# A change to a kernel

A Trainium2 kernel in raw Bass. Each change is traced through the code before it is run; then its result is given, and at the end why.

## The inputs

From the reference program:

~~~python
D_MODEL = 1024
BATCH = 1
SEQ = 256
DEPTH = 2
GROUP_WIDTH = D_MODEL // 2
D_MIX = 3 * GROUP_WIDTH
ATTN_HEADS = 4
ATTN_HEAD_DIM = GROUP_WIDTH // (2 * ATTN_HEADS)
Q_BLOCK = 128
SSD_HEAD_DIM = 64
SSD_HEADS = GROUP_WIDTH // SSD_HEAD_DIM
SSD_GROUPS = 2
SSD_STATE = 128
SSD_CONV = 4
SSD_CHUNK = 128
SSD_XBC = GROUP_WIDTH + 2 * SSD_GROUPS * SSD_STATE
SC_WIDTH = GROUP_WIDTH
SC_CONV = 3
D_FF = 2816
N_EXPERTS = 8
TOP_K = 2
D_FF_EXPERT = 3584
MOE_BLOCK = 256
EPS = 1e-6
QK_WIDTH = ATTN_HEADS * 2 * ATTN_HEAD_DIM
IN_WIDTHS = (QK_WIDTH, QK_WIDTH, ATTN_HEADS * 2 * ATTN_HEAD_DIM,
             GROUP_WIDTH, SSD_XBC, SSD_HEADS,
             SC_WIDTH, SC_WIDTH, SC_WIDTH)
IN_COLS = sum(IN_WIDTHS)
IN_SPLITS = tuple(int(v) for v in np.cumsum(IN_WIDTHS)[:-1])
kernel_name = 'hymba_style_diffattn_ssd_shortconv_moe'
~~~

The reference program's inputs, by name, type and shape:

~~~text
x: float32 [1, 256, 1024]
c: float32 [1, 1024]
w_mod: float32 [2, 1024, 6144]
b_mod: float32 [2, 6144]
norm_mix_pre: float32 [2, 1024]
norm_mix_post: float32 [2, 1024]
norm_ffn_pre: float32 [2, 1024]
norm_ffn_post: float32 [2, 1024]
w_in: float32 [2, 1024, 4616]
w_out: float32 [2, 1536, 1024]
lambda_qk: float32 [2, 4, 64]
attn_subln: float32 [2, 128]
ssd_conv_w: float32 [2, 4, 1024]
ssd_conv_b: float32 [2, 1024]
ssd_dt_bias: float32 [2, 8]
ssd_a_log: float32 [2, 8]
ssd_d: float32 [2, 8]
ssd_norm: float32 [2, 512]
sconv_w: float32 [2, 3, 512]
ffn_w1: float32 [1, 1024, 2816]
ffn_w3: float32 [1, 1024, 2816]
ffn_w2: float32 [1, 2816, 1024]
moe_router: float32 [1, 1024, 8]
moe_w1: float32 [1, 8, 1024, 3584]
moe_w3: float32 [1, 8, 1024, 3584]
moe_w2: float32 [1, 8, 3584, 1024]
~~~

## The kernel

This version passes the check below. Parts that the changes do not touch are left out, as marked.

~~~python
import math
from contextlib import ExitStack
import concourse.bass as bass
from concourse import mybir
ALU = mybir.AluOpType
ACT = mybir.ActivationFunctionType
AX = mybir.AxisListType
F32 = mybir.dt.float32
F32R = mybir.dt.float32r
I32 = mybir.dt.int32
U32 = mybir.dt.uint32
P = 128
EPS = 1e-6
NEG = -1e30
D = 1024
# ... lines 16 to 24 left out
NE = 8
FE = 3584
KT = D // P
TT = SEQ // P
# ... lines 29 to 40 left out
JOB_SLOTS = NCH * 6
EXTRA = 4
COL_RANK = [NE - 1, 0, 0, 3, 4, 5, 6, 1, 2]
COL_BIG, COL_SMALL, COL_LOOP = 1, 3, 7
NCOL = len(COL_RANK) + EXTRA
# ... lines 46 to 52 stand in the diff
PARTS = 4
NMOD = 6 * PARTS
FIRST_MOD = 2 * PARTS
# ... lines 56 to 58 left out
OUTS = [("xbc", 0), ("xbc", 1), ("xbc", 2), ("xbc", 3), ("q", 0), ("k", 0), ("v", 0), ("v", 1),
# ... lines 60 to 66 left out
BESIDE = {
    0: [("dt", 0)], 2: [("cum", 0)], 5: [("tok", 0)],
# ... lines 69 to 115 left out
    for ch in range(NCH):
        behind = [3, 1 if ch == 0 else 3, 6, 6, 3, 3] if ch < NCH - 1 else [6, 6, 6, 6, 2, 0]
        for (kind, half), n in zip([("w1", 0), ("w1", 1), ("w3", 0), ("w3", 1), ("w2", 0), ("w2", 1)], behind):
# ... lines 119 to 123 left out
GROUP = group()
AT = {slot: g for g, slot in enumerate(GROUP)}
LAST_C = NSMALL * NCH - 1
def steps_at(*steps):
    table = {}
    for g, step in steps:
        table.setdefault(min(g, G_SLOTS - 1), []).append(step)
    return table
def s_at(c):
    return max(AT["S", "w3", c, 1], AT["S", "w2", c - 1, 1] if c else 0)
def b_at(ch):
    return AT["B", "w3", ch, 1] + 3
def sum_at(j):
    return AT["S", "w2", NCH * j + NCH - 1, 1]
def lag(c):
    return 1 if c == LAST_C else 2
def half_order(ch):
    return (1, 0) if ch == NCH - 1 else (0, 1)
# ... lines 142 to 162 stand in the diff
                     (G_SLOTS, ("next", 0)))
def pe_rows(l, i):
    return PE_MODS.get(i, ()) if l == 0 else ()
# ... lines 166 to 269 left out
def build(nc, x, c, w_mod, b_mod, norm_mix_pre, norm_mix_post, norm_ffn_pre, norm_ffn_post,
# ... lines 271 to 275 left out
    def out_slot(l, i):
        kind, half = OUTS[i]
        if kind in TOKEN_MAJOR:
# ... lines 279 to 317 left out
    def job_source(e, kind, ch, half):
# ... lines 319 to 321 left out
        return v[bass.ds(e, 1), :, half * 4:half * 4 + 4, ch * FCH:(ch + 1) * FCH].rearrange("e p t n -> (e p) t n")
    with ExitStack() as ctx:
        def sb(name, shape, dt=F32, stack=ctx):
            return stack.enter_context(nc.sbuf_tensor(name, shape, dt))
        def sem(name):
            return ctx.enter_context(nc.semaphore(name))
# ... lines 328 to 336 left out
        with ExitStack() as routing:
            h_tok = sb("h_tok", [P, TT, D], F32, routing)
# ... lines 339 to 346 stand in the diff
        gate_last = sb("gate_last", [P, D])
        modc = sb("modc", [P, DEPTH, NM])
# ... lines 349 to 353 left out
        ident = sb("ident", [P, P])
# ... lines 355 to 385 left out
        PADU = SCONV - 1
# ... lines 387 to 424 left out
        f_lo = m("f_lo", [P, 2, 2, SEQ], F32R)
        dense.close()
# ... lines 427 to 434 stand in the diff
        a_lo = m("a_lo", [P, 2, 4, P], F32R)
        y_e = m("y_e", [P, D])
# ... lines 437 to 448 left out
        key, place, cap, few, base, step1, step_few, step7 = (m(n, [P, NE]) for n in (
            "key", "place", "cap", "few", "base", "step1", "step_few", "step7"))
        shift = m("shift", [P, NCOL])
# ... lines 452 to 454 left out
        ohk = m("ohk", [P, NCOL, NE])
        pick = m("pick", [P, TT, NCOL, NE])
        epick = m("epick", [P, NCOL, NE])
        larger = epick[:, 0:NE, :]
# ... lines 459 to 464 stand in the diff
        b_sum = xn
        gsel = y_moe[:].rearrange("p t d -> p (t d)")[:, 0:(2 + NSMALL) * TT * P].rearrange(
            "p (j t n) -> p j t n", j=2 + NSMALL, t=TT)
        G_BIG2, G_BIG1, G_SMALL = 0, 1, 2
        njf = m("njf", [P, 1])
        h_rows = nc.dram_tensor("tokens", (SEQ, D), F32, kind="Internal").ap()
        y_rows = nc.dram_tensor("moe_rows", ((NCOL + 1) * P, D), F32, kind="Internal").ap()
        ps = ctx.enter_context(nc.psum_tensor("ps", [P, 8, 512], F32))
        def pair(b):
            return ps[:, b:b + 2, :].rearrange("p b n -> p (b n)")
# ... lines 475 to 481 left out
        def whole_vector(n):
            l, v = n // 6, n % 6
            return 1 + max(k for k, (ll, i) in enumerate(mod_tiles) if (ll, i // PARTS) == (l, v))
        FIN_AT = {fin: n + 1 for n, fin in enumerate((l, i) for name, l, i in SCHED if name == "modfin")}
# ... lines 486 to 495 left out
        SUP, SGATE = 6, 7
        def ahead(job):
            return 0 if isinstance(job, int) else job * JOB_SLOTS + G_SLOTS
# ... lines 499 to 504 stand in the diff
            here = 0 if isinstance(job, int) else job * (2 * JOB_SLOTS) + 2 * G_SLOTS
            return [here + (ND + 2 * i + part + 1) for part in range(2)]
        def columns(part):
            return slice(part * PART, (part + 1) * PART)
# ... lines 509 to 511 left out
        lo_ready = sem("lo_ready")
# ... lines 513 to 615 left out
        stored = sem("stored")
        gsel_ready = sem("gsel_ready")
        tables = sem("tables")
# ... lines 619 to 626 stand in the diff
        block = ctx.enter_context(nc.Block())
        def through(name, l, i):
            return staged_at[name, l, i] + 1
# ... lines 630 to 633 left out
        def col(tile, row):
            return pcol[:, tile * P + row:tile * P + row + 1]
        def cols(tile, row, n):
            return pcol[:, tile * P + row:tile * P + row + n]
# ... lines 638 to 686 left out
        def _(pool):
# ... lines 688 to 715 left out
            def serve_blocks(l, name):
                r = rq(l, name)
                for t in range(TT):
                    pool.wait_ge(xs_ready, block_of(l, name, t))
                    nc.gpsimd.tensor_scalar(msq[:, r, t:t + 1], sumsq[:, r, t:t + 1], 1.0 / D, EPS, ALU.mult, ALU.add)
                    nc.gpsimd.drain()
                    nc.gpsimd.tensor_tensor(rstd[:, r, t:t + 1], msq[:, r, t:t + 1], neghalf[:, 0:1],
# ... lines 723 to 728 stand in the diff
                nc.gpsimd.memset(xn[:, 0, :], 0.0)
                nc.gpsimd.drain()
                for row, n in cleared:
                    pool.dma_start(y_rows[row:row + n, :], xn[0:n, 0, :]).then_inc(rows_cleared, 16)
# ... lines 733 to 756 left out
            pool.dma_start(y_rows[P:2 * P, :], y_e[:]).then_inc(y_kept, 16)
            pool.wait_ge(y_kept, 16)
            nc.gpsimd.drain().then_inc(y_free, 1)
            for j in range(NSMALL - 1):
                row = (COL_SMALL + j + 1) * P
                pool.wait_ge(ssum_out, j + 1)
                pool.dma_start(y_rows[row:row + SMALL, :], s_sum[0:SMALL, :]).then_inc(g_kept, 16)
                pool.wait_ge(g_kept, 16 * (j + 1))
                nc.gpsimd.drain().then_inc(s_free, 1)
            pool.wait_ge(h_kept, 32)
# ... lines 767 to 775 stand in the diff
                pool.wait_ge(xidx_ready, job + 1)
                pool.wait_ge(xt_done, job * 2 + 2)
                nc.gpsimd.tensor_tensor(tick[:], neghalf[:, 0:1], neghalf[:, 0:1], ALU.mult)
# ... lines 779 to 781 left out
                pool.dma_start(y_rows[bass.ds(job * P + (COL_LOOP - 1) * P, P), :], y_e[:]).then_inc(y_kept, 16)
                pool.wait_ge(y_kept, job * 16 + 16)
                nc.gpsimd.tensor_tensor(tick[:], neghalf[:, 0:1], neghalf[:, 0:1], ALU.mult).then_inc(y_free, 1)
            pool.wait_ge(g_kept, 16 * (NSMALL - 1 + TT))
            pool.wait_ge(rows_ready, 1)
            for t in range(TT):
                for k in range(2):
                    pool.indirect_dma_start(y_back[:, t, k, :], None, y_rows[:, :],
# ... lines 790 to 793 left out
        def _(act):
            act.wait_ge(c_landed, 16)
            nc.scalar.activation(c_act[:], c_raw[:], ACT.Silu).then_inc(c_ready, 1)
# ... lines 797 to 807 left out
            for tile, row, src in loads:
                act.dma_start(praw[row:row + src.shape[0], tile, :], src).then_inc(par_landed, 16)
# ... lines 810 to 819 left out
            nc.scalar.copy(mask_r[:], maskT[:]).then_inc(keep_ready, 1)
# ... lines 821 to 830 left out
            def copy_projection(l, i):
                kind, half = OUTS[i]
# ... lines 833 to 835 left out
                if kind == "v":
                    nc.scalar.copy(v_tok[:], ps[:, 0:TT, :]).then_inc(proj_out, 2)
                    return
                if kind == "z":
                    nc.scalar.activation(sz[:], ps[:, 0:TT, :], ACT.Silu).then_inc(proj_out, 2)
                    return
                two = slice(2 * half, 2 * half + 2)
                dst = {"xbc": convT, "q": qT, "k": kT, "gc": gcT, "gb": gbT, "u": uT[:, :, PADU:]}[kind][:, two, :]
                nc.scalar.copy(dst, ps[:, i % 2, :].rearrange("p (j n) -> p j n", j=2)).then_inc(proj_out, 1)
            n_split = 0
            n_mix = 0
            for name, l, i in SCHED:
                if name == "split":
# ... lines 849 to 852 left out
                    nc.scalar.copy(st_hi[k % STAGES][:], ring[:, n % RING, :]).then_inc(hi_ready, 1)
# ... lines 854 to 868 left out
                elif name == "norm":
                    n = 2 * l + i
                    act.wait_ge(mod_ready, FIN_AT[(l, 0) if i == 0 else LAST_FIN[l]])
                    for m in range(2):
                        g = NORM_ACT[m]
                        act.wait_ge(xnT_ready, 4 * n + g + 1)
                        for j in range(2):
                            kt = 2 * g + j
# ... lines 877 to 882 left out
                        for g in (2 * m, 2 * m + 1):
                            if g in NORM_DVE:
                                act.wait_ge(hT_ready, 2 * n + m + 1)
                            nc.scalar.copy(h_hi[:, 2 * g:2 * g + 2, :], hT[:, 2 * g:2 * g + 2, :]).then_inc(hh_ready, 1)
                elif name == "out":
                    copy_projection(l, i)
                elif name == "conv_out":
                    act.wait_ge(conv_acc, 4 * l + i + 1)
                    nc.scalar.activation(convT[:, 2 * i:2 * i + 2, :], cacc[:], ACT.Silu).then_inc(conv_done, 1)
# ... lines 892 to 911 left out
                elif name == "y":
                    if i == 0:
                        act.wait_ge(y_done, 2 * l + 1)
                        nc.scalar.copy(prev[:], ps[:, 5, :]).then_inc(state_ready, 1)
# ... lines 916 to 919 left out
                elif name == "sconv_split":
                    act.wait_ge(sconv_ready, 2 * l + i + 1)
                    nc.scalar.copy(sc_hi[:, 2 * i:2 * i + 2, :], gbT[:, 2 * i:2 * i + 2, :]).then_inc(mixh_ready, 1)
# ... lines 923 to 930 left out
                elif name == "pt_out":
                    n = P * (i % TT + 1)
                    act.wait_ge(pt_done, NU * l + i + 1)
                    nc.scalar.copy(ptT[:, i % 2, 0:n], ps[:, 7, 0:n]).then_inc(pt_ready, 1)
# ... lines 935 to 958 left out
                elif name == "grow":
# ... lines 960 to 962 left out
                    nc.scalar.copy((gate_row if i == 0 else gate_last if l else gate_ffn)[:],
                                   pair(grow_bank(l, i))).then_inc(grow_ready, 1)
                elif name == "post":
                    if (l, i) == (0, 1):
                        act.wait_ge(rows_cleared, 16 * CLEARED)
# ... lines 968 to 973 left out
                elif name == "up":
# ... lines 975 to 977 left out
                    nc.scalar.activation(f_silu[:], ps[:, 0, :].rearrange("p (j n) -> p j n", j=2),
                                         ACT.Silu).then_inc(f_sl, 1)
                elif name == "gate":
                    act.wait_ge(f_ac, i + 1)
                    nc.scalar.copy(f_hi[:, i % 2], f_act[:]).then_inc(f_h, 1)
# ... lines 983 to 987 left out
            def gathered_small(n, bank):
                act.wait_ge(gx_done, n)
                nc.scalar.copy(sx[:, :, 0:SMALL], ps[:, bank, :].rearrange("p (k n) -> p k n", k=KT)).then_inc(gx_hi, 1)
# ... lines 991 to 995 left out
            def split_of(job, i):
# ... lines 997 to 999 left out
                for part in map(columns, range(2)):
                    nc.scalar.copy(jst_hi[i % JSTAGES][:, part], ring[:, n % RING, part]).then_inc(hi_ready, 1)
# ... lines 1002 to 1004 left out
            for g in range(4):
                act.wait_ge(htok_done, g + 1)
                nc.scalar.copy(h_tok[:, g // 2, (g % 2) * 512:(g % 2 + 1) * 512], ps[:, 4 + g % 2, :]).then_inc(htok_h, 1)
# ... lines 1008 to 1014 left out
            def expert(job, first):
                def split(i):
                    split_of(job, i)
                def silu(ch):
                    act.wait_ge(st_used, ahead(job) + (ND + slot_of("w1", ch) + 1))
                    if ch:
                        act.wait_ge(m_ac, job * NCH + ch)
                    nc.scalar.activation(m_silu[:], ps[:, UPB, :], ACT.Silu).then_inc(m_sl, 1)
                def transposed(ch):
                    act.wait_ge(m_tp, job * NCH + (ch + 1))
                    nc.scalar.copy(a_hi[:, ch % 2], ps[:, TPB, :].rearrange("p (k n) -> p k n", k=4)).then_inc(m_th, 1)
# ... lines 1026 to 1029 left out
                if not first:
                    act.wait_ge(st_used, ahead(job) + (ND + 1))
                    act.wait_ge(y_free, job + 1)
                    nc.scalar.copy(y_e[:], pair(YB)).then_inc(ye_out, 1)
# ... lines 1034 to 1057 left out
            for g in range(G_SLOTS):
# ... lines 1059 to 1061 left out
                for part in map(columns, range(2)):
                    nc.scalar.copy(jst_hi[g % JSTAGES][:, part], ring[:, n % RING, part]).then_inc(hi_ready, 1)
                for step, c in GROUP_ACT.get(g, ()):
                    if step == "y0":
                        act.wait_ge(st_used, GD)
                        act.wait_ge(y_free, 1)
                        nc.scalar.copy(y_e[:], pair(YB)).then_inc(ye_out, 1)
                    elif step == "s1":
                        act.wait_ge(st_used, GD + AT["S", "w1", c, 1] + 1)
                        if c:
                            act.wait_ge(s_t1, c)
                        nc.scalar.copy(s_up, ps[:, SUP, :]).then_inc(s_out, 1)
                    elif step == "s3":
                        act.wait_ge(st_used, GD + AT["S", "w3", c, 1] + 1)
                        if c:
                            act.wait_ge(s_tp, c)
                        nc.scalar.copy(s_gate, ps[:, SGATE, :]).then_inc(s_out, 1)
                    elif step == "silu":
                        act.wait_ge(s_ad, c + 1)
                        nc.scalar.activation(s_silu, s_silu, ACT.Silu).then_inc(s_sl, 1)
                    elif step == "hi":
                        act.wait_ge(s_ac, c + 1)
                        if c:
                            act.wait_ge(st_used, GD + AT["S", "w2", c - 1, 1] + 1)
                        nc.scalar.copy(sa[:, :, 0:SMALL], s_act.rearrange("p (k n) -> p k n", n=SMALL)).then_inc(s_th, 1)
                    elif step == "rows":
                        gathered_small(5 + c, SUP)
                    elif step == "raw":
                        act.wait_ge(st_used, GD + sum_at(c) + 1)
                        if c:
                            act.wait_ge(ssum_done, c)
                        nc.scalar.copy(s_raw, pair(YB)).then_inc(sraw_ready, 1)
                    elif step == "sum":
                        act.wait_ge(ssum_done, c + 1)
                        if c:
                            act.wait_ge(s_free, c)
                        nc.scalar.copy(s_sum[0:SMALL, :], pair(YB)[0:SMALL, :]).then_inc(ssum_out, 1)
# ... lines 1099 to 1113 stand in the diff
                expert(job, False)
            act.wait_ge(y_free, n_jobs + 1)
            act.wait_ge(st_used, n_jobs * JOB_SLOTS + (G_SLOTS + ND))
            nc.scalar.copy(y_e[:, 0:512], ps[:, YB, :]).then_inc(ye_half, 1)
            act.wait_ge(sT_done, 1)
            nc.scalar.copy(selT[:].rearrange("p t n -> p (t n)"), ps[:, IDXB, 0:TT * P]).then_inc(sT_ready, 1)
# ... lines 1120 to 1123 left out
        def _(dve):
# ... lines 1125 to 1129 left out
            def raw(a):
                return a.bitcast(F32)
            def norm(l, s):
                n = 2 * l + s
                for m, g in enumerate(NORM_DVE):
                    dve.wait_ge(xnT_ready, 4 * n + g + 1)
                    for j in range(2):
                        kt = 2 * g + j
# ... lines 1138 to 1143 left out
                for g in range(4):
                    k = slice(2 * g, 2 * g + 2)
                    dve.wait_ge(hh_ready, 4 * n + g + 1)
                    nc.vector.tensor_tensor(h_lo[:, k, :], hT[:, k, :], raw(h_hi[:, k, :]), ALU.subtract).then_inc(hl_ready, 1)
# ... lines 1148 to 1172 left out
            for name, l, i in SCHED:
                if name == "split":
# ... lines 1175 to 1178 left out
                    nc.vector.tensor_tensor(ring_lo[:, n % RING, :], ring[:, n % RING, :], raw(st_hi[k % STAGES][:]),
                                            ALU.subtract).then_inc(lo_ready, 1)
                    n_split += 1
                elif name == "mod":
# ... lines 1183 to 1189 left out
                    for k in dve_rows(l, i):
                        kt = KT // PARTS * (i % PARTS) + k
# ... lines 1192 to 1351 left out
                elif name == "sconv_split":
                    two = slice(2 * i, 2 * i + 2)
                    dve.wait_ge(mixh_ready, 6 * l + i + 1)
                    nc.vector.tensor_tensor(sc_lo[:, two, :], gbT[:, two, :], raw(sc_hi[:, two, :]),
                                            ALU.subtract).then_inc(mixl_ready, 1)
# ... lines 1357 to 1409 left out
                elif name == "gate":
# ... lines 1411 to 1418 left out
                    nc.vector.tensor_tensor(f_lo[:, i % 2], f_act[:], raw(f_hi[:, i % 2]), ALU.subtract).then_inc(f_l, 1)
                elif name == "post":
                    if (l, i) == (0, 1):
                        dve.wait_ge(rows_cleared, 16 * CLEARED)
                    post_norm(l, i)
            def split_of(job, i):
                n = NS + i
                for part, count in zip(map(columns, range(2)), parts_of(i, job)):
                    dve.wait_ge(hi_ready, count)
                    nc.vector.tensor_tensor(ring_lo[:, n % RING, part], ring[:, n % RING, part],
                                            raw(jst_hi[i % JSTAGES][:, part]), ALU.subtract).then_inc(lo_ready, 1)
# ... lines 1430 to 1437 left out
            def gathered_lo(job, banks=XB):
                for g in range(2):
                    dve.wait_ge(xh_ready, job * 2 + (g + 1))
                    nc.vector.tensor_tensor(xe_lo[:, 4 * g:4 * g + 4, :],
                                            ps[:, banks[g], :].rearrange("p (k n) -> p k n", k=4),
                                            raw(xe_hi[:, 4 * g:4 * g + 4, :]), ALU.subtract).then_inc(xl_ready, 1)
            def gathered_small(n, bank):
                dve.wait_ge(gx_hi, n)
                nc.vector.tensor_tensor(sx[:, :, SMALL:], ps[:, bank, :].rearrange("p (k n) -> p k n", k=KT),
                                        raw(sx[:, :, 0:SMALL]), ALU.subtract).then_inc(gx_lo, 1)
            def gathered_big(n, x_hi, x_lo):
                for g in range(2):
                    dve.wait_ge(gx_hi, n + g)
                    nc.vector.tensor_tensor(x_lo[:, 4 * g:4 * g + 4, :],
                                            ps[:, XB[g], :].rearrange("p (k n) -> p k n", k=4),
                                            raw(x_hi[:, 4 * g:4 * g + 4, :]), ALU.subtract).then_inc(gx_lo, 1)
# ... lines 1454 to 1479 left out
            def ranks():
                nc.vector.scalar_tensor_tensor(out=key[:], in0=cnts[:], scalar=float(NE), in1=iota[:, 0:NE],
                                               op0=ALU.mult, op1=ALU.subtract)
                nc.vector.drain()
                nc.vector.memset(key[:, 0:1], -float(2 * NE))
# ... lines 1485 to 1490 left out
                for column, r in enumerate(COL_RANK):
                    nc.vector.tensor_scalar(ohk[:, column, :], place[:], float(r), None, ALU.is_equal)
                nc.vector.tensor_scalar(few[:], place[:], float(NE - 1 - NSMALL), None, ALU.is_ge)
                nc.vector.drain()
                nc.vector.tensor_tensor(few[:], few[:], ohk[:, 0, :], ALU.subtract)
                nc.vector.tensor_scalar(base[:], ohk[:, COL_BIG, :], float(P), float(P), ALU.mult, ALU.add)
                nc.vector.drain()
# ... lines 1498 to 1503 stand in the diff
                nc.vector.drain()
                nc.vector.tensor_tensor_scan(ranki[:], ones[:, 0:NE], over[:], 0.0, ALU.mult, ALU.add)
                nc.vector.memset(shift[:], 0.0)
# ... lines 1507 to 1513 stand in the diff
                                                   op0=ALU.is_equal, op1=ALU.mult)
                nc.vector.memset(ejobf[:], 0.0)
                nc.vector.drain()
                nc.vector.tensor_tensor(epick[:], ohk[:], iota[:, 0:NE].unsqueeze(1).to_broadcast([P, NCOL, NE]), ALU.mult)
                nc.vector.tensor_tensor(pick[:, 0, new], ohk[:, new], cap[:].unsqueeze(1).to_broadcast([P, EXTRA, NE]), ALU.mult)
                nc.vector.drain()
                nc.vector.tensor_reduce(ejobf[:, 1:], epick[:, 2:], AX.X, ALU.add)
                nc.vector.tensor_reduce(shift[:, new], pick[:, 0, new], AX.X, ALU.add)
# ... lines 1522 to 1589 left out
            def expert(job, first):
                def split(i):
                    split_of(job, i)
                def product(ch):
                    dve.wait_ge(m_sl, job * NCH + (ch + 1))
                    dve.wait_ge(st_used, ahead(job) + (ND + slot_of("w3", ch) + 1))
                    nc.vector.tensor_tensor(m_act[:, ch % 2, :], m_silu[:], ps[:, GATEB, :], ALU.mult).then_inc(m_ac, 1)
                def transposed(ch):
                    dve.wait_ge(m_th, job * NCH + (ch + 1))
                    nc.vector.tensor_tensor(a_lo[:, ch % 2], ps[:, TPB, :].rearrange("p (k n) -> p k n", k=4), raw(a_hi[:, ch % 2]),
                                            ALU.subtract).then_inc(m_tl, 1)
# ... lines 1601 to 1640 left out
            for g in range(G_SLOTS):
                n = GN + g
                for part, count in zip(map(columns, range(2)), parts_of(JOB_SLOTS + g)):
                    dve.wait_ge(hi_ready, count)
                    nc.vector.tensor_tensor(ring_lo[:, n % RING, part], ring[:, n % RING, part],
                                            raw(jst_hi[g % JSTAGES][:, part]), ALU.subtract).then_inc(lo_ready, 1)
                for step, c in GROUP_DVE.get(g, ()):
# ... lines 1648 to 1661 left out
                    elif step == "lo":
                        dve.wait_ge(s_th, c + 1)
                        nc.vector.tensor_tensor(sa[:, :, SMALL:], s_act.rearrange("p (k n) -> p k n", n=SMALL),
                                                raw(sa[:, :, 0:SMALL]), ALU.subtract).then_inc(s_tl, 1)
                    elif step == "rows":
# ... lines 1667 to 1691 stand in the diff
                        back_rows()
                    elif step == "select":
                        select(mskj, COL_LOOP)
# ... lines 1695 to 1722 left out
        def _(pe):
            used = [0]
            def weights(l, name, i):
                k = used[0]
                used[0] += 1
                pe.wait_ge(lo_ready, k + 1)
# ... lines 1729 to 1731 left out
            mm = nc.tensor.matmul
            def product(dst, left, right, start, stop):
                (lh, ll), (rh, rl) = left, right
                mm(dst, lh, rh, start=start, stop=False)
                mm(dst, lh, rl, start=False, stop=False)
                return mm(dst, ll, rh, start=False, stop=stop)
# ... lines 1738 to 1763 left out
            for name, l, i in SCHED:
                if name == "pemod":
# ... lines 1766 to 1771 left out
                    for j in range(KT):
                        for k in pe_rows(l, i):
                            kt = KT // PARTS * (i % PARTS) + k
# ... lines 1775 to 1795 left out
                elif name == "xnT":
# ... lines 1797 to 1801 left out
                    for t in range(TT):
# ... lines 1803 to 1806 left out
                        for g in range(4):
                            if g % 2 == 0:
                                pe.wait_ge(xn_ready, 2 * (TT * n + t) + g // 2 + 1)
                            for j in range(2):
                                kt = 2 * g + j
# ... lines 1812 to 1823 left out
                elif name == "out":
                    kind, half = OUTS[i]
                    n = NOUT * l + i
                    if kind in TOKEN_MAJOR:
                        if half == 0 and n:
                            pe.wait_ge(proj_out, n)
                        wh, wl = weights(l, name, i)
                        for t in range(TT):
                            for k in range(4):
                                kt = 4 * half + k
# ... lines 1834 to 1837 left out
                    else:
                        if n >= 2:
                            pe.wait_ge(proj_out, n - 1)
                        wh, wl = weights(l, name, i)
# ... lines 1842 to 1857 left out
                elif name == "cum":
# ... lines 1859 to 1861 left out
                    mm(ps[:, SSDB, ALC:ALC + SH], ones[:], dA[:, 0, :], start=True, stop=True).then_inc(cum_done, 1)
# ... lines 1863 to 1955 left out
                elif name == "wout":
# ... lines 1957 to 1961 left out
                    wh, wl = weights(l, name, i)
# ... lines 1963 to 1972 left out
                elif name in ("up", "gate"):
# ... lines 1974 to 1976 left out
                    wh, wl = weights(l, name, i)
# ... lines 1978 to 1986 left out
                elif name == "down":
                    wh, wl = weights(l, name, i)
# ... lines 1989 to 2015 left out
            mm(ps[:, RB, 24:40], ones[:], msk[:, 0, :].unsqueeze(1).to_broadcast([P, TT, NE]), start=True, stop=False,
               skip_group_check=True)
            mm(ps[:, RB, 16:32], strict[:], msk[:].rearrange("p t e -> p (t e)"), start=False, stop=False, skip_group_check=True)
            mm(ps[:, RB, 32:40], ones[:], msk[:, 1, :], start=False, stop=True, skip_group_check=True).then_inc(pos_done, 1)
# ... lines 2020 to 2032 left out
            def gather_big(j):
                for g in range(2):
                    for k in range(4):
                        kt = 4 * g + k
# ... lines 2037 to 2040 left out
            def gather(job, banks=XB):
                pe.wait_ge(xg_landed, job * 16)
                for g in range(2):
                    for k in range(4):
                        kt = 4 * g + k
# ... lines 2046 to 2048 left out
            for g in range(2):
                pe.wait_ge(htok_h, 3 + g)
                for k in range(4):
                    kt = 4 * g + k
# ... lines 2053 to 2061 left out
            def expert(job, first=False):
# ... lines 2063 to 2070 left out
                def transpose(ch):
                    pe.wait_ge(m_ac, job * NCH + (ch + 1))
                    for k in range(4):
                        last = nc.tensor.transpose(ps[:, TPB, k * P:(k + 1) * P], m_act[:, ch % 2, k * P:(k + 1) * P], ident[:])
                    last.then_inc(m_tp, 1)
                for ch in range(NCH + 1):
                    if ch < NCH:
                        for b, kind in ((UPB, "w1"), (GATEB, "w3")):
                            if ch:
                                pe.wait_ge(m_sl if b == UPB else m_ac, job * NCH + ch)
                            for kh in range(2):
# ... lines 2082 to 2085 left out
                                for k in range(4):
                                    if k % 2 == 0:
                                        pe.wait_ge(lo_ready, parts[k // 2])
                                    kt = 4 * kh + k
# ... lines 2090 to 2099 left out
                    if ch:
                        pe.wait_ge(m_tl, job * NCH + ch)
                        for kh in range(2):
# ... lines 2103 to 2112 left out
                            for k in range(2):
                                pe.wait_ge(lo_ready, parts[k])
                                for half in range(2):
                                    s = slice(half * 512, (half + 1) * 512)
                                    kk = 2 * kh + k
                                    last = product(ps[:, YB + half, :], (a_hi[:, (ch - 1) % 2, kk, :], a_lo[:, (ch - 1) % 2, kk, :]),
                                                   (wh[:, k, s], wl[:, k, s]), ch == 1 and kk == 0, ch == NCH and kk == 3)
# ... lines 2120 to 2123 left out
            for g, (who, kind, c, h) in enumerate(GROUP):
                if g == 0:
                    pe.wait_ge(gx_lo, 5)
                parts = parts_of(JOB_SLOTS + g)
                a = 2 if kind == "w2" else 4
                wh, wl = [s.rearrange("p (a b) -> p a b", a=a)
                          for s in (jst_hi[g % JSTAGES][:], ring_lo[:, (GN + g) % RING, :])]
# ... lines 2131 to 2153 stand in the diff
                elif kind != "w2":
                    if kind == "w1" and h == 0:
# ... lines 2156 to 2159 left out
                    if kind == "w3" and h == 0:
# ... lines 2161 to 2165 left out
                    bank = SUP if kind == "w1" else SGATE
                    for k in range(4):
                        if k % 2 == 0:
                            pe.wait_ge(lo_ready, parts[k // 2])
                        kt = 4 * h + k
                        last = both(bank, sx[:, kt, :], wh[:, k, :], wl[:, k, :], kt == 0, kt == KT - 1)
                else:
# ... lines 2173 to 2178 left out
                    for k in range(2):
                        pe.wait_ge(lo_ready, parts[k])
                        kk = 2 * h + k
                        for half in range(2):
                            s = slice(half * 512, (half + 1) * 512)
                            last = both(YB + half, sa[:, kk, :], wh[:, k, s], wl[:, k, s], c % NCH == 0 and kk == 0,
                                        c % NCH == NCH - 1 and kk == 3)
                last.then_inc(st_used, 1)
                for step, c in GROUP_PE.get(g, ()):
                    if step == "sT1":
                        pe.wait_ge(s_out, 2 * c + 1)
                        for k in range(4):
                            last = nc.tensor.transpose(ps[:, SUP, k * P:(k + 1) * P], s_up[:, k * P:(k + 1) * P], ident[:])
                        last.then_inc(s_t1, 1)
                    elif step == "sT3":
                        pe.wait_ge(s_out, 2 * c + 2)
                        for k in range(4):
                            last = nc.tensor.transpose(ps[:, SGATE, k * P:(k + 1) * P], s_gate[:, k * P:(k + 1) * P], ident[:])
                        last.then_inc(s_tp, 1)
# ... lines 2198 to 2209 stand in the diff
                            last = mm(ps[0:SMALL, YB + half, :], fold[:], s_raw[:, half * 512:(half + 1) * 512],
                                      start=True, stop=True)
# ... lines 2212 to 2215 left out
            pe.wait_ge(b_out, TT * NCH)
# ... lines 2217 to 2219 left out
            for t in range(TT):
                last = nc.tensor.transpose(ps[:, IDXB, t * P:(t + 1) * P], sel[:, t, :], ident[:])
# ... lines 2222 to 2253 left out
~~~

## The check

Each version is built for the chip and then run in the instruction-level simulator with its race detector on. The run must end, and the outputs must be finite and agree with the reference within bounds. A version can fail by a data race, a semaphore race, a deadlock, NaN or inf, wrong values, a read of memory that it has not written, or a refusal by the build. The simulator fills memory that was never written with NaN and refuses most reads of bytes that still belong to an earlier tile.

## Change 1, to the kernel above

~~~diff
--- before.py
+++ after.py
@@ -46,7 +46,9 @@
 SMALL = 64
 NSMALL = 4
 NOTHER = NE - 2 - NSMALL
-CLEARED = EXTRA + NSMALL + 1
+CLEARED = EXTRA + NSMALL + 2
+HALF_BIG = 112
+BIG = 2 * HALF_BIG
 LOOP_MIN, LOOP_MAX = 1 + NOTHER, 1 + NOTHER + EXTRA
 G_SLOTS = (1 + NSMALL) * JOB_SLOTS
 NQ = FF // 256
@@ -142,21 +144,21 @@
 PLACES_C = 22
 CS, BS = range(NSMALL * NCH), range(NCH)
 GROUP_PE = steps_at(*[(AT["S", "w3", c, 1], ("sT1", c)) for c in CS], *[(s_at(c), ("sT3", c)) for c in CS], *[(s_at(NCH * j - 1), ("rows", j)) for j in range(1, NSMALL)],
-                    *[(b_at(ch), ("bT", ch)) for ch in BS], *[(sum_at(j) + 3, ("sum", j)) for j in range(NSMALL - 1)],
+                    *[(sum_at(j) + 3, ("sum", j)) for j in range(NSMALL - 1)],
                     (sum_at(NSMALL - 1), ("next", 0)),
                     (G_SLOTS, ("sum", NSMALL - 1)))
 GROUP_ACT = steps_at((2, ("y0", 0)),
                      *[(AT["S", "w1", c, 1] + 2, ("s1", c)) for c in CS], *[(AT["S", "w3", c, 1] + 2, ("s3", c)) for c in CS],
                      *[(s_at(c) + lag(c), ("silu", c)) for c in CS], *[(s_at(NCH * j - 1) + 2, ("rows", j)) for j in range(1, NSMALL)],
                      *[(s_at(c) + lag(c) + 1, ("hi", c)) for c in CS],
-                     *[(AT["B", "w1", ch, 1] + 2, ("bsilu", ch)) for ch in BS], *[(b_at(ch) + 2, ("bhi", ch)) for ch in BS],
+                     *[(AT["B", "w1", ch, 1] + 2, ("bsilu", ch)) for ch in BS], *[(b_at(ch), ("bhi", ch)) for ch in BS],
                      *[(sum_at(j) + 2, ("raw", j)) for j in range(NSMALL - 1)],
                      *[(sum_at(j) + 5, ("sum", j)) for j in range(NSMALL - 1)],
                      (G_SLOTS, ("next", 0)), (G_SLOTS, ("raw", NSMALL - 1)))
 GROUP_DVE = steps_at(*[(AT["S", "w3", c, 1] + lag(c), ("add", c)) for c in CS],
                      *[(s_at(c) + lag(c), ("act", c)) for c in CS], *[(s_at(NCH * j - 1) + 2, ("rows", j)) for j in range(1, NSMALL)],
                      *[(s_at(c) + lag(c) + 1, ("lo", c)) for c in CS],
-                     *[(AT["B", "w3", ch, 1] + 2, ("bact", ch)) for ch in BS], *[(b_at(ch) + 2, ("blo", ch)) for ch in BS],
+                     *[(AT["B", "w3", ch, 1] + 2, ("bact", ch)) for ch in BS], *[(b_at(ch) + 1, ("blo", ch)) for ch in BS],
                      *[(AT["B", "w2", ch, 1] + 2, ("bsum", ch)) for ch in BS],
                      (14, ("gates", 0)), (50, ("back", 0)),
                      (s_at(PLACES_C - 2) + 2, ("select", 0)), (AT["S", "w3", PLACES_C + 1, 0], ("places", 0)),
@@ -339,8 +341,6 @@
         y_back = sb("y_back", [P, TT, 2, D])
         with ExitStack() as mixing:
             qk = sb("qk", [P, KT, SEQ], F32, mixing)
-        xb_hi = sb("xb_hi", [P, KT, P], F32R)
-        xb_lo = sb("xb_lo", [P, KT, P], F32R)
         praw = sb("praw", [P, 3, P])
         pcol = sb("pcol", [P, 3 * P])
         gate_row = sb("gate_row", [P, D])
@@ -427,8 +427,9 @@
         m = sb
         jst_hi = st_hi + [m(f"stage_hi{i}", [P, SLOT], F32R) for i in range(STAGES, JSTAGES)]
         y_moe = m("y_moe", [P, TT, D])
-        xe_hi = m("xe_hi", [P, KT, P], F32R)
-        xe_lo = m("xe_lo", [P, KT, P], F32R)
+        x_all_hi = m("x_all_hi", [P, TT, KT, P], F32R)
+        x_all_lo = m("x_all_lo", [P, TT, KT, P], F32R)
+        (xe_hi, xb_hi), (xe_lo, xb_lo) = [[x[:, t] for t in range(TT)] for x in (x_all_hi, x_all_lo)]
         m_silu = m("m_silu", [P, FCH])
         m_act = m("m_act", [P, 2, FCH])
         a_hi = m("a_hi", [P, 2, 4, P], F32R)
@@ -459,6 +460,10 @@
         ejobf = m("ejobf", [P, NCOL - 1])
         fold = m("fold", [P, SMALL])
         sx = m("sx", [P, KT, 2 * SMALL], F32R)
+        def big(a):
+            return a.rearrange("p (k n) -> p k n", k=4)[:, :, 0:BIG]
+        m_big, a_big_hi, a_big_lo = big(m_act[:].rearrange("p t n -> p (t n)")), *[
+            big(a[:].rearrange("p t k n -> p (t k n)")) for a in (a_hi, a_lo)]
         s_up, s_gate = gate_row[:, 0:FCH], gate_row[:, FCH:]
         s_silu, s_act = m_silu[:, 0:FCH // 2], m_silu[:, FCH // 2:]
         s_sum, s_raw = y_back[:, 1, 0, :], y_back[:, 1, 1, :]
@@ -499,6 +504,8 @@
         def ahead_landed(job):
             return 0 if isinstance(job, int) else job * (16 * JOB_SLOTS // RING) + 16 * G_SLOTS // RING
         PART = SLOT // 2
+        def big_of(bank, f):
+            return ps[:, bank + f, :].rearrange("p (k n) -> p k n", k=2)[:, :, 0:BIG]
         def halves(bank):
             return ps[:, bank, :].rearrange("p (k two n) -> p k n two", two=2, n=SMALL)
         def parts_of(i, job=0):
@@ -619,8 +626,8 @@
         gx_done, gx_hi, gx_lo = sem("gx_done"), sem("gx_hi"), sem("gx_lo")
         s_t1, s_ad = sem("s_t1"), sem("s_ad")
         s_out, s_tp, s_sl, s_ac, s_th, s_tl = (sem(n) for n in ("s_out", "s_tp", "s_sl", "s_ac", "s_th", "s_tl"))
-        b_sl, b_ac, b_tp, b_th, b_tl, b_done, b_out = (sem(n) for n in (
-            "b_sl", "b_ac", "b_tp", "b_th", "b_tl", "b_done", "b_out"))
+        b_sl, b_ac, b_th, b_tl, b_done, b_out = (sem(n) for n in (
+            "b_sl", "b_ac", "b_th", "b_tl", "b_done", "b_out"))
         sraw_ready, ssum_done, ssum_out = sem("sraw_ready"), sem("ssum_done"), sem("ssum_out")
         g_kept = sem("g_kept")
         s_free = sem("s_free")
@@ -723,6 +730,7 @@
                                             ALU.pow).then_inc(xr_ready, 1)
             cleared = [(k * P, P) for k in [0] + list(range(COL_LOOP + NOTHER, NCOL + 1))]
             cleared += [((COL_SMALL + j + 1) * P + SMALL, P - SMALL) for j in range(NSMALL - 1)]
+            cleared += [((COL_BIG + 1) * P + BIG, 2 * P - BIG)]
             assert len(cleared) == CLEARED
             def clear_rows():
                 pool.wait_ge(xnT_ready, 4 * 2)
@@ -767,9 +775,9 @@
             pool.wait_ge(xidx_ready, 1)
             fetch()
             for t in range(TT):
-                row = (COL_BIG + t + 1) * P
+                row = (COL_BIG + 1) * P + t * HALF_BIG
                 pool.wait_ge(b_out, TT * NCH)
-                pool.dma_start(y_rows[row:row + P, :], b_sum[:, t, :]).then_inc(g_kept, 16)
+                pool.dma_start(y_rows[row:row + HALF_BIG, :], b_sum[0:HALF_BIG, t, :]).then_inc(g_kept, 16)
             pool.wait_ge(routed, 1)
             n_jobs = pool.value_load(njob[0:1, 0:1], min_val=LOOP_MIN, max_val=LOOP_MAX)
             with pool.Fori(1, n_jobs) as job:
@@ -1099,15 +1107,15 @@
                     elif step == "bsilu":
                         act.wait_ge(st_used, GD + AT["B", "w1", c, 1] + 1)
                         if c:
-                            act.wait_ge(b_tp, TT * c)
-                        for t in range(TT):
-                            nc.scalar.activation(m_act[:, t, :], ps[:, t, :], ACT.Silu).then_inc(b_sl, 1)
+                            act.wait_ge(b_tl, TT * c)
+                        for f in range(2):
+                            nc.scalar.activation(m_big[:, 2 * f:2 * f + 2], big_of(0, f), ACT.Silu).then_inc(b_sl, 1)
                     elif step == "bhi":
                         if c:
                             act.wait_ge(st_used, GD + AT["B", "w2", c - 1, 1] + 1)
-                        for t in range(TT):
-                            act.wait_ge(b_tp, TT * c + t + 1)
-                            nc.scalar.copy(a_hi[:, t], ps[:, t, :].rearrange("p (k n) -> p k n", k=4)).then_inc(b_th, 1)
+                        for f in range(2):
+                            act.wait_ge(b_ac, 2 * c + f + 1)
+                            nc.scalar.copy(a_big_hi[:, 2 * f:2 * f + 2], m_big[:, 2 * f:2 * f + 2]).then_inc(b_th, 1)
                     elif step == "next":
                         gathered_hi(1, [SGATE, SUP])
             with act.Fori(1, n_jobs) as job:
@@ -1498,6 +1506,9 @@
                 nc.vector.scalar_tensor_tensor(out=cap[:], in0=few[:], scalar=float(SMALL - P), in1=base[:],
                                                op0=ALU.mult, op1=ALU.add)
                 nc.vector.drain()
+                nc.vector.scalar_tensor_tensor(out=cap[:], in0=ohk[:, COL_BIG, :], scalar=float(BIG - 2 * P), in1=cap[:],
+                                               op0=ALU.mult, op1=ALU.add)
+                nc.vector.drain()
             def more_jobs():
                 new = slice(NCOL - EXTRA, NCOL)
                 nc.vector.tensor_tensor(over[:], cnts[:], cap[:], ALU.is_gt)
@@ -1507,7 +1518,7 @@
                 nc.vector.drain()
                 nc.vector.tensor_tensor(rank[:], ranki[:], over[:], ALU.subtract)
                 nc.vector.tensor_scalar(njf[:], ranki[:, NE - 1:NE], float(LOOP_MIN), None, ALU.add)
-                nc.vector.memset(shift[:, COL_BIG + 1:COL_BIG + 2], float(P))
+                nc.vector.memset(shift[:, COL_BIG + 1:COL_BIG + 2], float(HALF_BIG))
                 nc.vector.drain()
                 for k in range(EXTRA):
                     nc.vector.scalar_tensor_tensor(out=ohk[:, NCOL - EXTRA + k, :], in0=rank[:], scalar=float(k), in1=over[:],
@@ -1667,25 +1678,26 @@
                         gathered_small(5 + c, SUP)
                     elif step == "bact":
                         dve.wait_ge(st_used, GD + AT["B", "w3", c, 1] + 1)
-                        for t in range(TT):
-                            dve.wait_ge(b_sl, TT * c + t + 1)
-                            nc.vector.tensor_tensor(m_act[:, t, :], m_act[:, t, :], ps[:, 2 + t, :], ALU.mult).then_inc(b_ac, 1)
+                        for f in range(2):
+                            dve.wait_ge(b_sl, 2 * c + f + 1)
+                            nc.vector.tensor_tensor(m_big[:, 2 * f:2 * f + 2], m_big[:, 2 * f:2 * f + 2], big_of(2, f),
+                                                    ALU.mult).then_inc(b_ac, 1)
                     elif step == "blo":
-                        for t in range(TT):
-                            dve.wait_ge(b_th, TT * c + t + 1)
-                            nc.vector.tensor_tensor(a_lo[:, t], ps[:, t, :].rearrange("p (k n) -> p k n", k=4),
-                                                    raw(a_hi[:, t]), ALU.subtract).then_inc(b_tl, 1)
+                        for f in range(2):
+                            dve.wait_ge(b_th, 2 * c + f + 1)
+                            nc.vector.tensor_tensor(a_big_lo[:, 2 * f:2 * f + 2], m_big[:, 2 * f:2 * f + 2],
+                                                    raw(a_big_hi[:, 2 * f:2 * f + 2]), ALU.subtract).then_inc(b_tl, 1)
                     elif step == "bsum":
                         for n_half, t in enumerate(half_order(c)):
                             if n_half == 0:
                                 dve.wait_ge(b_done, c + 1)
                             else:
                                 dve.wait_ge(st_used, GD + AT["B", "w2", c, 1] + 1)
-                            part = pair(2 - 2 * t)
+                            part, total = pair(2 - 2 * t)[0:HALF_BIG, :], b_sum[0:HALF_BIG, t, :]
                             if c == 0:
-                                nc.vector.tensor_copy(b_sum[:, t, :], part).then_inc(b_out, 1)
+                                nc.vector.tensor_copy(total, part).then_inc(b_out, 1)
                             else:
-                                nc.vector.tensor_tensor(b_sum[:, t, :], part, b_sum[:, t, :], ALU.add).then_inc(b_out, 1)
+                                nc.vector.tensor_tensor(total, part, total, ALU.add).then_inc(b_out, 1)
                     elif step == "gates":
                         gates()
                     elif step == "back":
@@ -2131,23 +2143,29 @@
                 if who == "B" and kind != "w2":
                     if c and h == 0:
                         pe.wait_ge(b_out, TT * c)
-                    for t, (x_hi, x_lo) in enumerate(((xe_hi, xe_lo), (xb_hi, xb_lo))):
-                        for k in range(4):
-                            if t == 0 and k % 2 == 0:
-                                pe.wait_ge(lo_ready, parts[k // 2])
-                            kt = 4 * h + k
-                            last = product(ps[:, t + (0 if kind == "w1" else 2), :], (x_hi[:, kt, :], x_lo[:, kt, :]),
-                                           (wh[:, k, :], wl[:, k, :]), kt == 0, kt == KT - 1)
+                    for k in range(4):
+                        if k % 2 == 0:
+                            pe.wait_ge(lo_ready, parts[k // 2])
+                        kt = 4 * h + k
+                        x_hi, x_lo = [x[:, :, kt, 0:HALF_BIG] for x in (x_all_hi, x_all_lo)]
+                        for f in range(4):
+                            dst = big_of(0 if kind == "w1" else 2, f // 2)[:, f % 2].rearrange("p (t n) -> p t n", t=TT)
+                            cols = slice(f * P, (f + 1) * P)
+                            mm(dst, wh[:, k, cols], x_hi, start=(kt == 0 and f % 2 == 0), stop=False, skip_group_check=True)
+                            mm(dst, wh[:, k, cols], x_lo, start=False, stop=False, skip_group_check=True)
+                            last = mm(dst, wl[:, k, cols], x_hi, start=False, stop=(kt == KT - 1), skip_group_check=True)
                 elif who == "B":
+                    if h == 0:
+                        pe.wait_ge(b_ac, 2 * c + 2)
+                    pe.wait_ge(b_tl, 2 * c + h + 1)
                     for t in half_order(c) if h else range(TT):
-                        if h == 0:
-                            pe.wait_ge(b_tl, TT * c + t + 1)
+                        tok = slice(t * HALF_BIG, (t + 1) * HALF_BIG)
                         for k in range(2):
                             pe.wait_ge(lo_ready, parts[k])
                             kk = 2 * h + k
                             for half in range(2):
                                 s = slice(half * 512, (half + 1) * 512)
-                                last = product(ps[:, 2 - 2 * t + half, :], (a_hi[:, t, kk, :], a_lo[:, t, kk, :]),
+                                last = product(ps[0:HALF_BIG, 2 - 2 * t + half, :], (a_big_hi[:, kk, tok], a_big_lo[:, kk, tok]),
                                                (wh[:, k, s], wl[:, k, s]), kk == 0, kk == 3)
                         if h and t == half_order(c)[0]:
                             last.then_inc(b_done, 1)
@@ -2198,12 +2216,6 @@
                     elif step == "rows":
                         pe.wait_ge(s_ad, NCH * c)
                         gather_small(c, SUP)
-                    elif step == "bT":
-                        for t in range(TT):
-                            pe.wait_ge(b_ac, TT * c + t + 1)
-                            for k in range(4):
-                                last = nc.tensor.transpose(ps[:, t, k * P:(k + 1) * P], m_act[:, t, k * P:(k + 1) * P], ident[:])
-                            last.then_inc(b_tp, 1)
                     elif step == "sum":
                         pe.wait_ge(sraw_ready, c + 1)
                         for half in range(2):
~~~

### Trace

1. The diff, hunk by hunk.
 - Constants: `CLEARED` grows by one; `HALF_BIG = 112` and `BIG = 224` are new.
 - Step tables: `bT` leaves `GROUP_PE`; `bhi` moves to `b_at(ch)` on ACT and `blo` to `b_at(ch) + 1` on DVE.
 - SBUF: `xb_hi` and `xb_lo` leave the place after `qk`; `x_all_hi` and `x_all_lo` appear after `dense.close()`, with `xe_*` and `xb_*` as views.
 - Views: `m_big`, `a_big_hi`, `a_big_lo`, and `big_of` over PSUM banks 0 to 3.
 - Semaphores: `b_tp` is dropped.
 - Pool: one more cleared block; the big expert's two stores take 112 rows each.
 - ACT: `bsilu` and `bhi` work on transposed activations.
 - DVE: `cap` and `shift` for the big column; `bact`, `blo` and `bsum` take new shapes.
 - PE: w1/w3 of B put the weights stationary; w2 takes 112-token slices; the `bT` branch goes.

2. Does `CLEARED` agree with the list? `COL_RANK` has 9 entries, so `NCOL` is 13, and `NOTHER` is 2. The first list is 0 plus `range(9, 14)`, 6 blocks. The small tails add 3 and the new line adds 1, making 10. `EXTRA + NSMALL + 2` is 10. The assert holds.

3. Do the row stores tile the region? `(COL_BIG + 1) * P` is 256. The stores cover 256..367 and 368..479, and the cleared block is 480 for 32 rows, ending at 511. The small region starts at `(COL_SMALL + 1) * P`, 512. There is neither overlap nor gap.

4. Does the capacity agree? For the big column `base` is 128 + 128 = 256, and the added instruction adds `BIG - 2 * P`, which is -32, giving 224. It reads `cap` after a `drain()` and is followed by another. `shift` for column 2 becomes 112, so positions 112 to 223 land in the second half. Columns 112 to 127 of each gather are not read by the new slices. The code that builds the indices back is left out; rows 256 + position stay contiguous.

5. Are the B up and gate matmuls legal, and do they accumulate correctly? Weights `wh[:, k, cols]` are 128 by 128, the moving operand is [128, 2, 112], and `dst` is 224 columns seen as 2 by 112. In bank 0, f = 0 occupies columns 0..223 and f = 1 columns 256..479. At kt 0, f = 0 starts and clears the bank's bits. f = 1 does not start, finds its bits clear and overwrites. The PSUM page of the Trainium skill names this idiom: `first_mm` only on the first matmul in the bank, with disjoint columns for the later groups. For f = 2 and 3 the same happens in bank 1. At kt 7 everything adds. Accumulation closes.

6. Is `m_big` guarded? At c = 0, `bsilu` raises `b_sl` to 2. `bact` waits for 1 and 2 and raises `b_ac` to 2. `bhi` waits for `b_ac` 1 and 2 and raises `b_th` to 2. `blo` waits on `b_th` and raises `b_tl` to 2. At c = 1, `bsilu` waits `b_tl` at 2 before overwriting `m_big`, and that count comes after both readers. At c = 3, the waits are `b_tl` 6, then `b_ac` 7 and 8. Each semaphore gains two per chunk, so the counts match.

7. Are `a_big_*` and banks 0 to 3 guarded without `b_tp`? `bhi` still waits for `st_used` of the previous w2, and `blo` comes behind `b_th`. The first w2 half waits `b_ac` at 2c + 2. That proves both `bact` reads of banks 2 and 3 done, and through `b_sl` both `bsilu` reads of banks 0 and 1. It reads kk 0 and 1, which `b_tl` at 2c + 1 covers; the second half waits 2c + 2. The next w1 waits `b_out` at `TT * c`. These orders are closed by waits.

8. Can the moved steps deadlock? With w3's last slot called s, `bact` is at s + 2, `bhi` at s + 3 and `blo` at s + 4. Each waits only for an earlier slot of another engine. `behind` puts 6 slots after w3's second half, so w2 is due near s + 7. No cycle appears in the printed lines.

9. Does the space fit? `xb_*` and `xe_*` were four tensors of 8 × 128 × 4 = 4096 bytes per partition. `x_all_*` are two of 8192. The total alive after `dense.close()` is unchanged. Position is another matter.

10. What lay where `xb_hi` was? The lines are `with ExitStack() as mixing:` and `qk = sb("qk", [P, KT, SEQ], F32, mixing)`. That stack closes at once, so `qk` is deallocated at build time and the next tensors take its bytes. `qk` is 8 × 256 × 4 = 8192 bytes. `xb_hi` plus `xb_lo` was exactly 8192. So `qk`, a mixing buffer, shared its bytes with tensors first written in the expert phase.

11. What now takes those bytes? With both gone, allocation goes on with `praw` (3 × 128 × 4 = 1536, offsets 0..1535), `pcol` (1536, offsets 1536..3071), `gate_row` (4096, offsets 3072..7167), and then `gate_last`, whose first 1024 bytes are offsets 7168..8191. Tile kt of `qk` is at offset 1024·kt. Tiles 1 and 2 cover `pcol`, tiles 3 to 6 cover `gate_row`, and tile 7 the start of `gate_last`.

12. Are the two uses separate in time? `pcol` holds the parameter columns read through `col` and `cols`, loaded from `praw`, which ACT fills by DMA before the schedule. Lines that use `qk` are left out. Its size matches four q tiles plus four k tiles of 256 tokens, and `copy_projection` writes `qT` and `kT` on ACT in each layer. If those are its views, ACT writes over `pcol` while layer 0 runs.

13. Is there an order that makes this harmless? The projection copy increments `proj_out`, and no printed wait makes it follow all of DVE's reads of `pcol`. The Trainium skill's overview says engines synchronise only through semaphores, and unsynced access to the same memory is a hazard. The `xbc` projections precede q and k in `OUTS`, so convolution work on their results sits beside the q copy. Even where some chain did order the accesses, layer 1 would read parameters overwritten by layer 0's mixing values.

14. New local names: `cols` becomes local to the PE function, hiding the outer helper; an earlier PE call of `cols(...)` would break the build. No printed PE line calls it, so nothing follows from it.

15. Weighing. The big-expert rewrite traces clean: counts, rows, banks and accumulation agree. The fault is the removed pair of tensors that padded `qk`'s overlay. `qk` now falls on `pcol`, `gate_row` and `praw`, and `pcol` is live in the same phase. The expected first sign is an unordered write and read on those bytes, a data race. Wrong values come second, should every conflicting access happen to be ordered. The forecast is failure by data race.

Verdict before the run: it fails with a data race (chance of passing: 9 in 100).

### Result

The version read memory that it had not written, or went out of bounds.

~~~text
RuntimeError: Attempt to read data for sbuf tensor pcol (id: 19) accessed memory that's potentially conflicting with
  - qk (line 327, 
~~~

## Why change 1 failed

Another version passed the same check. Against the failing version:

~~~diff
--- before.py
+++ after.py
@@ -341,6 +341,7 @@
         y_back = sb("y_back", [P, TT, 2, D])
         with ExitStack() as mixing:
             qk = sb("qk", [P, KT, SEQ], F32, mixing)
+        x_all_lo = sb("x_all_lo", [P, TT, KT, P], F32R)
         praw = sb("praw", [P, 3, P])
         pcol = sb("pcol", [P, 3 * P])
         gate_row = sb("gate_row", [P, D])
@@ -428,7 +429,6 @@
         jst_hi = st_hi + [m(f"stage_hi{i}", [P, SLOT], F32R) for i in range(STAGES, JSTAGES)]
         y_moe = m("y_moe", [P, TT, D])
         x_all_hi = m("x_all_hi", [P, TT, KT, P], F32R)
-        x_all_lo = m("x_all_lo", [P, TT, KT, P], F32R)
         (xe_hi, xb_hi), (xe_lo, xb_lo) = [[x[:, t] for t in range(TT)] for x in (x_all_hi, x_all_lo)]
         m_silu = m("m_silu", [P, FCH])
         m_act = m("m_act", [P, 2, FCH])
~~~

`qk` is allocated in `with ExitStack() as mixing:`, which closes at once, so its 8 × 256 × 4 = 8192 bytes per partition go to the tensors declared next. Before the change those were `xb_hi` and `xb_lo`, 4096 bytes each: exactly that space. The change deletes both lines. `praw` (1536), `pcol` (1536), `gate_row` (4096) and the first 1024 bytes of `gate_last` then fall on `qk`, with `pcol` at offsets 1536 to 3071.

The message reports a read of `pcol` whose bytes potentially conflict with `qk`. So `qk` had likely been accessed before that read; which instructions met is not named. The rule, that most reads of bytes that still belong to another overlapping tensor are refused, comes from the message and from the check as described.

The repair's added `x_all_lo = sb("x_all_lo", [P, TT, KT, P], F32R)` right after `qk` takes 2 × 8 × 128 × 4 = 8192 bytes, the whole hole, and the matching deletion keeps it single. That cures the layout: `pcol` no longer shares bytes with `qk`.

A chip has one copy of those bytes, so parameters overwritten by `qk` data would be harmed there too, likely as wrong values; not run.

The trace in hindsight. Steps 10 to 12 found the cause: the lost 8192-byte filler and `pcol` under `qk`. The slip is in step 15, which turned the overlap into "The expected first sign is an unordered write and read on those bytes, a data race". That assumed the race detector would speak first. The check described on the page "refuses most reads of bytes that still belong to an earlier tile". `qk` and `pcol` are two tensors over the same bytes, so a read of `pcol` bytes that `qk` wrote last meets that refusal even when a semaphore orders the pair. An order found in step 13 would therefore not have made the version pass.

Step 12 guessed that `qT` and `kT` are views of `qk`; the size fits, but no printed line shows it, and the message does not need it. Step 8 says w2 is due near s + 7 from `behind` alone; the merging code is not printed, so that number is unsupported. The overlap arithmetic in step 11 recounts correctly.

To carry over. When a change moves or deletes a tensor declared just after a scoped allocation closes, add up in bytes which tensors now land in the freed space, and check that none is live while the scoped tensor is in use. Where a tensor may be read after another has written over its bytes and the two accesses are ordered, forecast the checker's ownership refusal rather than a race; sharing bytes alone is no fault, as `xb_hi` and `xb_lo` shared `qk`'s in the version that passed.
